# A change to a kernel

A Trainium2 kernel in raw Bass. Each change is traced through the code before it is run; then its result is given, and at the end why.

## The inputs

From the reference program:

~~~python
D_MODEL = 1024
BATCH = 1
SEQ = 512
DEPTH = 1
DEC_BATCH = 8
DEC_SEQ = 16
PAST_LEN = 1024
CHUNK = 64
CONV_W = 4
LRU_WIDTH = 1024
LRU_HEADS = 8
LRU_BLOCK = LRU_WIDTH // LRU_HEADS
LRU_C = 8.0
D_INNER = 2 * D_MODEL
SSD_HEAD_DIM = 64
SSD_HEADS = D_INNER // SSD_HEAD_DIM
SSD_GROUPS = 4
HEADS_PER_GROUP = SSD_HEADS // SSD_GROUPS
D_STATE = 128
SSD_CONV_DIM = D_INNER + 2 * SSD_GROUPS * D_STATE
N_BRANCH = 2
FFN_DIM = 2816
EPS = 1e-6
IN_COLS = 2 * LRU_WIDTH + D_INNER + SSD_CONV_DIM + SSD_HEADS + N_BRANCH * D_MODEL
kernel_name = 'hybrid_rglru_ssd_macaron_stream_step'
~~~

The reference program's inputs, by name, type and shape:

~~~text
x_prompt: float32 [1, 512, 1024]
x_sample: float32 [8, 16, 1024]
state_lru_conv: float32 [1, 8, 3, 1024]
state_lru_h: float32 [1, 8, 1024]
state_ssd_conv: float32 [1, 8, 3, 3072]
state_ssd_h: float32 [1, 8, 32, 64, 128]
norm_ffn1_g: float32 [1, 1024]
ffn1_w_up: float32 [1, 1024, 5632]
ffn1_w_down: float32 [1, 2816, 1024]
norm_mix_g: float32 [1, 1024]
w_in: float32 [1, 1024, 9248]
b_gate: float32 [1, 2048]
lru_conv_w: float32 [1, 4, 1024]
lru_conv_b: float32 [1, 1024]
lru_w_rg: float32 [1, 8, 128, 128]
lru_b_rg: float32 [1, 1024]
lru_w_ig: float32 [1, 8, 128, 128]
lru_b_ig: float32 [1, 1024]
lru_lambda: float32 [1, 1024]
ssd_conv_w: float32 [1, 4, 3072]
ssd_conv_b: float32 [1, 3072]
ssd_dt_bias: float32 [1, 32]
ssd_A_log: float32 [1, 32]
ssd_D: float32 [1, 32]
ssd_norm_g: float32 [1, 2048]
w_br_lru: float32 [1, 1024, 1024]
w_br_ssd: float32 [1, 2048, 1024]
w_out: float32 [1, 1024, 1024]
norm_ffn2_g: float32 [1, 1024]
ffn2_w_up: float32 [1, 1024, 5632]
ffn2_w_down: float32 [1, 2816, 1024]
norm_final_g: float32 [1024]
~~~

## The kernel

This version passes the check below. Parts that the changes do not touch are left out, as marked.

~~~python
from contextlib import ExitStack
import concourse.bass as bass
from concourse import mybir
F32 = mybir.dt.float32
F32R = mybir.dt.float32r
ACT = mybir.ActivationFunctionType
ALU = mybir.AluOpType
P = 128
D_MODEL = 1024
SEQ, DEC_B, DEC_L = 512, 8, 16
TOK = SEQ + DEC_B * DEC_L
HALF = TOK // 2
KT = D_MODEL // P
NT = TOK // P
FFN = 2816
FFN_GROUPS = [8, 8, 6]
HEADS, HD, NS = 32, 64, 128
GROUPS, HPG = 4, 8
PAIRS = HPG // 2
D_INNER = 2048
CONV_TILES = KT + 24
COL_GATE, COL_Z, COL_XBC, COL_DT, COL_MIX = 1024, 2048, 4096, 7168, 7200
HIST = 3
EXT_P = HIST + SEQ
EXT = EXT_P + DEC_B * (HIST + DEC_L)
TAIL = HIST * (1 + DEC_B)
EPS = 1e-6
TINY = 1e-30
GELU_C, GELU_A = 0.7978845608028654, 0.044715
UP_UNITS = [2 * n for n in FFN_GROUPS]
FFN_UNITS = sum(UP_UNITS) + 8 * len(FFN_GROUPS)
PRE_OUTS = 2 + 2 * NT
U_FFN1, O_FFN1 = 0, PRE_OUTS
U_LRU, O_LRU = U_FFN1 + FFN_UNITS, O_FFN1 + FFN_UNITS
U_DT, O_DT = U_LRU + 2 * KT, O_LRU + 2 * KT
GRP_UNITS, GRP_OUTS = 18, 30
UG_Z, UG_MIX, UG_BR = 6, 10, 14
OG_Z = 6
OG_MIX = (10, 15, 20, 21)
OG_OLD, OG_NEW = (11, 16), (13, 18)
OG_BR = 22
U_GRP, O_GRP = U_DT + 1, O_DT + 1
U_MRG, O_MRG = U_GRP + GROUPS * GRP_UNITS, O_GRP + GROUPS * GRP_OUTS
O_TAIL, TAIL_OUTS = O_MRG + KT, 5
U_OUT, O_OUT = U_MRG + KT, O_TAIL + TAIL_OUTS
U_FFN2, O_FFN2 = U_OUT + KT, O_OUT + KT
U_END, O_FIN = U_FFN2 + FFN_UNITS, O_FFN2 + FFN_UNITS
V_SCW, V_SCB, V_LCB = 0, 96, 120
V_LCW, V_BR, V_BI, V_LAM, V_NF1, V_NMIX, V_NF2, V_SNG, V_BG = (128 + x for x in (0, 32, 40, 48, 56, 64, 72, 80, 96))
V_SET1 = 112
SQ_FFN1, SQ_MIX, SQ_GRP, SQ_FFN2 = 0, KT, 2 * KT, 2 * KT + GROUPS * PAIRS
LV_P, LV_Q, LV_LA, LV_IX, LV_V, LV_U0, LV_AH, LV_U1, LV_A0, LV_SCAN, LV_Y = range(1, 12)
LV = 11
LA_G2, LA_TR, LA_TI, LA_TG, LA_A, LA_T2, LA_A2, LA_SQ = range(1, 9)
LA = 8
SA_BT, SA_L, SA_ES = 1, 2, 3
SA = 3
SV_CBM, SV_XD, SV_XDD, SV_G, SV_T1, SV_T2, SV_H0, SV_H1, SV_Y = range(1, 10)
SV, SV_Y_LAST = 9, 7
SV_GRP = 4 * SV + SV_Y_LAST
SP_XT, SP_CB, SP_SEG, SP_YD, SP_E, SP_YO, SP_ST = range(1, 8)
SP, SP_GRP = 7, 4 * 7 + 6
DT_V, DT_A = 16, 8
N_PARAMS, N_CONST = 17, 18
SEMAPHORES = """const xin0 xin1 xin2 xin3 xin4 params w_in0 w_in1 w_hi_done w_lo_done out_ready out_free
# ... lines 66 to 70 left out
def feature_tile(buf, i):
    return buf[:, bass.ds(i, 1), :].rearrange("p o n -> p (o n)")
def halves(ap):
    return ap.rearrange("p (h c) -> p h c", h=2)
def sampled(ap):
    return ap.rearrange("p (b c) -> p b c", b=DEC_B)
def layer(nc, x_prompt, x_sample, state_lru_conv, state_lru_h, state_ssd_conv, state_ssd_h,
# ... lines 78 to 84 left out
    with ctx:
        def sb(stack, name, shape, dt=F32):
            return stack.enter_context(nc.sbuf_tensor(name, shape, dt))
        s = {n: ctx.enter_context(nc.semaphore(n)) for n in SEMAPHORES}
# ... lines 89 to 181 left out
        pu = [ctx.enter_context(nc.psum_tensor(f"pu{i}", [P, 2, 512], F32)) for i in range(2)]
        pn = [ctx.enter_context(nc.psum_tensor(f"pn{i}", [P, 2, 512], F32)) for i in range(2)]
        x_spill = nc.dram_tensor("x_spill", [P, KT * TOK], F32, kind="Internal").ap()
        e_spill = nc.dram_tensor("e_spill", [HEADS, TOK], F32, kind="Internal").ap()
        gate_spill = nc.dram_tensor("gate_spill", [KT, P, 2 * TOK], F32, kind="Internal").ap()
        gate_buf = (rtmp[:, :], ext[:, HIST:HIST + TOK], ext[:, HIST:HIST + TOK], rtmp[:, :])
        def v(col, n=1):
            return vec[:, bass.ds(col, n)]
        def out(o):
            return pu[o % 2][:, :, 0:HALF]
        FFNS = ((U_FFN1, O_FFN1, 0, ffn1_w_up[0], ffn1_w_down[0]),
                (U_FFN2, O_FFN2, 22, ffn2_w_up[0], ffn2_w_down[0]))
        W_IN = w_in[0]
# ... lines 195 to 197 left out
        def ffn_plan(u, o, ci):
            for gi, n in enumerate(FFN_GROUPS):
                yield gi, n, u, o, ci, u + 2 * n, o + 2 * n
                u, o, ci = u + 2 * n + KT, o + 2 * n + KT, ci + n
        block = ctx.enter_context(nc.Block())
        @block.sync
        def _(sp):
            def load(k, base, per, i, src, nk=KT, wide=False):
                side = (base + k) % 2
                if not (isinstance(i, int) and base + per * i + k < 2):
                    sp.wait_ge(s["w_lo_done"], per * i + (base + k - 1))
                dst = w_raw[:, side, 0:nk, :]
                if wide:
                    dst = w_raw[:, side, :, :].rearrange("p (k two) c -> p k (two c)", two=2)
                sp.dma_start(dst, src).then_inc(s[f"w_in{side}"], 16)
            def cols(w, c, k0=0, nk=KT, width=P):
                return w[k0 * P:(k0 + nk) * P, bass.ds(c, width)].rearrange("(k p) c -> p k c", p=P)
            def load_ffn(u, o, ci, w_up, w_down, first):
                tile0 = 0
                for gi, n, uu, _, _, ud, _ in ffn_plan(u, o, ci):
                    start = 0
                    if first and gi == 0:
                        for k in range(2):
                            load(k, 0, 2, 0, cols(w_up, k * FFN))
                        start = 1
                    with sp.Fori(start, n) as i:
                        for k in range(2):
                            load(k, uu, 2, i, cols(w_up, i * P + (tile0 * P + k * FFN)))
                    with sp.Fori(0, KT // 2) as i:
                        for k in range(2):
                            load(k, ud, 2, i, cols(w_down, i * (2 * P) + k * P, tile0, n), n)
                    tile0 += n
            for t in range(NT):
                src = x_prompt[0, t * P:(t + 1) * P, :] if t < NT - 1 else x_sample.rearrange("b l d -> (b l) d")
                sp.dma_start(x_rows[:, t, :], src).then_inc(s[f"xin{t}"], 16)
            load_ffn(*FFNS[0], True)
            with sp.Fori(0, KT) as j:
                for k in range(2):
                    load(k, U_LRU, 2, j, cols(W_IN, j * P + k * COL_GATE))
            load(0, U_DT, 1, 0, cols(W_IN, COL_DT))
            with sp.Fori(0, GROUPS) as g:
                for k in range(PAIRS):
                    load(k, U_GRP, GRP_UNITS, g, cols(W_IN, g * 512 + (COL_XBC + k * P)))
# ... lines 241 to 247 left out
                for r in range(4):
                    src = w_br_ssd[0][bass.ds(g * 512, 512), 256 * r:256 * (r + 1)].rearrange("(k p) c -> p k c", p=P)
                    load(UG_BR + r, U_GRP, GRP_UNITS, g, src, wide=True)
            sp.wait_ge(s["gate_out"], GROUPS * 64)
            with sp.Fori(1, KT // 2 + 1) as i1:
                for m in range(2):
                    load(m, U_MRG - 2, 2, i1, cols(w_br_lru[0], i1 * 256 + (m * P - 256)))
                for m in range(2):
                    sp.wait_ge(s["mg_v"], i1 * 2 + (m - 1))
                    sp.dma_start(gates[:, m, :], gate_spill[bass.ds(i1 * 2 + (m - 2), 1)].rearrange(
                        "o p t -> p (o t)")).then_inc(s[f"gate_in{m}"], 16)
            with sp.Fori(0, KT // 2) as i:
                for k in range(2):
                    load(k, U_OUT, 2, i, cols(w_out[0], i * 256 + k * P))
            load_ffn(*FFNS[1], False)
            for t in range(NT):
                sp.wait_ge(s["out_free"], O_FIN + t + 1)
# ... lines 265 to 270 left out
        def _(pool):
            steps = [0]
            def chain(ins):
                steps[0] += 1
                ins.then_inc(s["const"], 1)
                pool.wait_ge(s["const"], steps[0])
# ... lines 277 to 289 left out
            for mask, inner in ((sampled(le_mask[:, 1, :]), [[0, DEC_L]]), (sampled(gt_mask[:, 1, :]), [[0, DEC_L]]),
                                (seq_mask[:, :], [])):
                chain(pool.affine_select(out=mask, in_=mask, compare_op=ALU.is_ge, fill=0.0, base=0,
                                         pattern=[[-DEC_L, DEC_B]] + inner, channel_multiplier=1))
                chain(pool.affine_select(out=mask, in_=mask, compare_op=ALU.is_ge, fill=0.0, base=DEC_L - 1,
                                         pattern=[[DEC_L, DEC_B]] + inner, channel_multiplier=-1))
            v4 = sel[:, :, :].rearrange("h q (two p) -> h q two p", two=2)
            chain(pool.affine_select(out=v4, in_=v4, compare_op=ALU.not_equal, fill=1.0, base=0,
                                     pattern=[[-2, PAIRS], [-1, 2], [0, HD]], channel_multiplier=1))
            assert steps[0] == N_CONST, steps
            pool.wait_ge(s["out_free"], O_LRU)
            pool.dma_start(x_spill, resid[:, :, :].rearrange("p k t -> p (k t)")).then_inc(s["spill"], 16)
            pool.memset(ext[:, 0:HIST], 0.0).then_inc(s["hist_in"], 1)
            pool.memset(acc_ssd[:, 0, :], 0.0).then_inc(s["htail_in"], 1)
            pool.memset(acc_ssd[:, 1:KT, :], 0.0).then_inc(s["acc_zero"], 1)
            def history(n, c):
                pool.wait_ge(s["conv"], n * 7 + 1)
                dst = ext[:, EXT_P:EXT].rearrange("p (b c) -> p b c", b=DEC_B)[:, :, 0:HIST]
                src = hist[:, bass.ds(c, 1), :].rearrange("p o (b w) -> p (o b) w", b=DEC_B)
                pool.tensor_copy(dst, src).then_inc(s["hist_in"], 1)
            def last_rows(n, c):
                pool.wait_ge(s["ext_in"], n * 3 + 3)
                dst = tail[:, bass.ds(c, 1), :].rearrange("p o w -> p (o w)")
                pool.tensor_copy(dst[:, 0:HIST], ext[:, SEQ:EXT_P]).then_inc(s["tail_in"], 1)
                src = ext[:, EXT_P:EXT].rearrange("p (b c) -> p b c", b=DEC_B)[:, :, DEC_L:DEC_L + HIST]
                pool.tensor_copy(dst[:, HIST:TAIL].rearrange("p (b w) -> p b w", b=DEC_B), src).then_inc(s["tail_in"], 1)
                pool.wait_ge(s["tail_in"], n * 2 + 2)
            with pool.Fori(0, KT) as j:
                pool.wait_ge(s["gates_mm"], j + 1)
                pool.dma_start(w_gates[:, 0, :], lru_w_rg[0, bass.ds(j, 1)].rearrange("o i j -> i (o j)")).then_inc(s["wg_in"], 16)
                pool.dma_start(w_gates[:, 1, :], lru_w_ig[0, bass.ds(j, 1)].rearrange("o i j -> i (o j)")).then_inc(s["wg_in"], 16)
                history(j, j)
                last_rows(j, j)
                pool.wait_ge(s["lru_v"], j * LV + LV_SCAN)
                dst = h_tail[:, bass.ds(j, 1), :].rearrange("p o b -> p (o b)")
                pool.tensor_copy(dst[:, 0:1], h_seq[:, SEQ - 1:SEQ]).then_inc(s["htail_in"], 1)
                pool.tensor_copy(dst[:, 1:1 + DEC_B], h_seq[:, SEQ + DEC_L - 1:TOK:DEC_L]).then_inc(s["htail_in"], 1)
            pool.wait_ge(s["dt_v"], DT_V)
            pool.wait_ge(s["dt_a"], DT_A)
            pool.dma_start(e_spill, e_row[:, :]).then_inc(s["e_out"], 16)
            pool.wait_ge(s["e_out"], 16)
            with pool.Fori(0, GROUPS) as g:
                pool.wait_ge(s["out_free"], g * GRP_OUTS + O_GRP)
                pool.dma_start(e_g[:, :], e_spill[bass.ds(g * HPG, HPG), :]).then_inc(s["eg_in"], 16)
                with nc.allow_non_contiguous_dma(reason="one number per head"):
                    pool.dma_start(d_g[:, :], ssd_D[0, bass.ds(g * HPG, HPG)].rearrange("(h o) -> h o", o=1)).then_inc(s["eg_in"], 16)
                pool.memset(ht[:, :, :], 0.0).then_inc(s["ht_zero"], 1)
                def load_state(qq):
                    for a in range(2):
                        pool.dma_start(h0[:, a, :, :], h_src[bass.ds(g * PAIRS + (2 * qq + a), 1)].rearrange(
                            "o r b n -> r (o b) n")).then_inc(s["h0_in"], 16)
                load_state(0)
                for q in range(PAIRS + 2):
                    n = g * 6 + (KT + q)
                    c = g * PAIRS + (KT + q) if q < PAIRS else g + (KT + 16 + 4 * (q - PAIRS))
                    history(n, c)
                    last_rows(n, c)
                for t in range(NT):
                    if t > 0:
                        pool.wait_ge(s["ssd_p"], g * SP_GRP + (SP * (t - 1) + SP_SEG))
                    le = le_mask[:, t // (NT - 1), :].unsqueeze(1).to_broadcast([P, HPG, P])
                    for part, dst in ((da_hr, m_hi), (da_lo, m_lo)):
                        col = part[:, t, bass.ds(g * HPG, HPG)]
                        if part is da_hr:
                            col = col.bitcast(F32)
# ... lines 355 to 378 left out
        def _(pe):
            def open_out(o):
                if not (isinstance(o, int) and o < 2):
                    pe.wait_ge(s["out_free"], o - 1)
            def products(dst, side, tiles, hi, lo, ready=None):
                n, at, ins = 3 * len(tiles), 0, None
                for k, c in tiles:
                    if ready:
                        ready(k)
                    for w, a in ((w_hi, hi), (w_hi, lo), (w_lo, hi)):
                        for h in range(2):
                            ins = pe.matmul(dst[:, h, :], w[:, side, c, :], a[:, k, h * HALF:(h + 1) * HALF],
                                            start=(at == 0), stop=(at == n - 1))
                        at += 1
                ins.then_inc(s["out_ready"], 1)
            def unit(ub, ob, per_u, per_o, i, hi, lo, nk=KT, ready=None):
                pe.wait_ge(s["w_lo_done"], i * per_u + (ub + 1))
                open_out(i * per_o + ob)
                products(out(ob), ub % 2, [(t, t) for t in range(nk)], hi, lo, ready)
            def norm_sum(sq_end):
                pe.wait_ge(s["sq_added"], sq_end)
                for h in range(2):
                    ins = pe.matmul(pn[0][:, h, 0:HALF], ones[:, :], rvar[:, h * HALF:(h + 1) * HALF],
                                    start=True, stop=True)
                ins.then_inc(s["sq_summed"], 1)
            def ffn(u, o, ci, sq0):
                norm_sum(sq0 + KT)
                def cut(k):
                    pe.wait_ge(s["xl_done"], sq0 + (k + 1))
                for gi, n, uu, ou, cc, ud, od in ffn_plan(u, o, ci):
                    with pe.Fori(0, n) as i:
                        for k in range(2):
                            unit(uu + k, ou + k, 2, 2, i, act_hi, act_lo,
                                 ready=cut if gi == 0 and k == 0 else None)
                    def hidden(k):
                        if k >= n - 2:
                            pe.wait_ge(s["ff_lo"], cc + (k + 1))
                    with pe.Fori(0, KT // 2) as i:
                        for k in range(2):
                            unit(ud + k, od + k, 2, 2, i, h_hi, h_lo, n, ready=hidden if k == 0 else None)
# ... lines 419 to 441 left out
            norm_sum(SQ_MIX + KT)
            with pe.Fori(0, KT) as j:
                for k in range(2):
                    unit(U_LRU + k, O_LRU + k, 2, 2, j, act_hi, act_lo,
                         ready=(lambda t: pe.wait_ge(s["xl_done"], SQ_MIX + t + 1)) if k == 0 else None)
                pe.wait_ge(s["wg_in"], j * 32 + 32)
                pe.wait_ge(s["conv"], j * 7 + 8)
                for w in range(2):
                    for h in range(2):
                        ins = pe.matmul(pn[w][:, h, 0:HALF], w_gates[:, w, :], xc[:, h * HALF:(h + 1) * HALF],
                                        start=True, stop=True)
                ins.then_inc(s["gates_mm"], 1)
            unit(U_DT, O_DT, 1, 1, 0, act_hi, act_lo)
# ... lines 455 to 464 left out
            pe.matmul(pn[1][:, 1, 0:(NT - 1) * HEADS], ones[:, :],
                      da_col[:, 0:NT - 1, :].rearrange("p t h -> p (t h)"),
                      start=True, stop=True).then_inc(s["dt_p"], 1)
            pe.wait_ge(s["dt_a"], DT_A)
            with pe.Fori(0, GROUPS) as g:
                def grp_unit(k, nk=KT):
                    unit(U_GRP + k, O_GRP + k, GRP_UNITS, GRP_OUTS, g, act_hi, act_lo)
                def sv(t, step):
                    pe.wait_ge(s["ssd_v"], g * SV_GRP + (SV * t + step))
                def scores(t):
# ... lines 475 to 483 left out
                    pe.matmul(pn[0][:, 1, P:2 * P], xf[:, PAIRS, tile], xf[:, PAIRS + 1, tile],
                              start=True, stop=True).then_inc(s["ssd_p"], 1)
                    pe.wait_ge(s["m_built"], g * (2 * NT) + (2 * t + 2))
                    if t == 0:
# ... lines 488 to 498 left out
                def inner(t):
                    sv(t, SV_G)
                    for h in range(HPG):
                        r = HD * (h % 2)
                        ins = pe.matmul(pn[0][r:r + HD, 0, (h // 2) * P:(h // 2 + 1) * P], xd[:, h, :], lmat[:, h, :],
                                        start=True, stop=True)
                    ins.then_inc(s["ssd_p"], 1)
                    for q in range(PAIRS):
                        ins = pe.matmul(pn[1][:, 0, q * P:(q + 1) * P], sel[:, q, :], e_g[:, t * P:(t + 1) * P],
                                        start=True, stop=True)
                    ins.then_inc(s["ssd_p"], 1)
                def gate_unit(f):
                    unit(U_GRP + UG_MIX + f, O_GRP + OG_MIX[f], GRP_UNITS, GRP_OUTS, g, act_hi, act_lo)
# ... lines 512 to 522 left out
                for t in range(NT - 1):
# ... lines 524 to 536 left out
                    pe.matmul(pn[1][:, 1, :], b_tok[:, :], xdd[:, :, :].rearrange("p h d -> p (h d)"),
                              start=True, stop=True).then_inc(s["ssd_p"], 1)
                sv(NT - 2, SV_H1)
                for q in range(PAIRS):
# ... lines 541 to 546 left out
                for qq in range(2):
# ... lines 548 to 554 left out
                    for a in range(2):
                        q = 2 * qq + a
                        pe.wait_ge(s["out_free"], g * GRP_OUTS + (O_GRP + OG_OLD[qq] + a + 1))
                        for b in range(DEC_B):
                            c = SEQ + b * DEC_L
                            ins = pe.matmul(pn[0][:, 1, q * P + b * DEC_L:q * P + (b + 1) * DEC_L], h0_t[:, a, b, :],
                                            xf[:, PAIRS + 1, c:c + DEC_L], start=True, stop=True)
                    if qq == 1:
                        ins.then_inc(s["ssd_p"], 1)
                    for a in range(2):
# ... lines 565 to 567 left out
                        for b in range(2):
                            ins = pe.matmul(pu[o % 2][:, b, :], xdd[:, 2 * q:2 * q + 2, :].rearrange("p h d -> p (h d)"),
                                            b_seq[:, 4 * b:4 * b + 4, :].rearrange("p b n -> p (b n)"),
                                            start=True, stop=True)
                        ins.then_inc(s["out_ready"], 1)
                    gate_unit(1 + qq)
                norm_sum(g * PAIRS + (SQ_GRP + PAIRS))
                gate_unit(3)
                for r in range(4):
                    pe.wait_ge(s["w_lo_done"], g * GRP_UNITS + (U_GRP + UG_BR + r + 1))
                    for m in range(2):
                        o = O_GRP + OG_BR + 2 * r + m
                        open_out(g * GRP_OUTS + o)
                        products(out(o), (U_GRP + UG_BR + r) % 2, [(k, 2 * k + m) for k in range(PAIRS)], yn_hi, yn_lo,
                                 ready=(lambda k: pe.wait_ge(s["xl_done"], g * PAIRS + (SQ_GRP + k + 1)))
                                 if r == 0 and m == 0 else None)
            with pe.Fori(0, KT // 2) as i:
                for m in range(2):
                    unit(U_MRG + m, O_MRG + m, 2, 2, i, yl_hi, yl_lo,
# ... lines 587 to 597 left out
            ins.then_inc(s["out_ready"], 1)
            with pe.Fori(0, KT // 2) as i:
                for k in range(2):
                    unit(U_OUT + k, O_OUT + k, 2, 2, i, act_hi, act_lo,
# ... lines 602 to 611 left out
        def _(act):
            def cut_weights(u, per, i):
                side = u % 2
                act.wait_ge(s[f"w_in{side}"], i * (8 * per) + 16 * (u // 2 + 1))
                act.activation(w_hi[:, side, :, :], w_raw[:, side, :, :], ACT.Copy).then_inc(s["w_hi_done"], 1)
            def take(u, o, per_u, per_o, i, ahead=True):
                act.wait_ge(s["out_ready"], i * per_o + (o + 1))
                if ahead:
                    cut_weights(u + 2, per_u, i)
            def square_tile(sq, side, src):
                if not (isinstance(sq, int) and sq < 2):
                    act.wait_ge(s["sq_added"], sq - 1)
                act.activation(squares[:, side, :], src, ACT.Square).then_inc(s["sq_done"], 1)
            def norm_rstd(n, scale):
                act.wait_ge(s["sq_summed"], n + 1)
                act.activation(halves(rtmp[:, :]), pn[0][:, :, 0:HALF], ACT.Ln, scale=scale,
                               bias=eps_col[:, 0:1]).then_inc(s["rs_act"], 1)
                act.wait_ge(s["rs_act"], n * 2 + 1)
                act.activation(rstd[:, :], rtmp[:, :], ACT.Exp, scale=-0.5).then_inc(s["rs_act"], 1)
            def norm_cut(sq0, count, hi):
                for k in range(count):
                    act.wait_ge(s["xn_done"], sq0 + (k + 1))
                    act.activation(hi[:, k, :], squares[:, k % 2, :], ACT.Copy).then_inc(s["xh_done"], 1)
            def ffn(u, o, ci, n_norm, sq0, final):
                norm_rstd(n_norm, 1.0 / D_MODEL)
                norm_cut(sq0, KT, act_hi)
                for gi, n, uu, ou, cc, ud, od in ffn_plan(u, o, ci):
                    with act.Fori(0, n) as i:
                        take(uu, ou, 2, 2, i)
                        act.activation(halves(ff_t[:, :]), out(ou), ACT.Tanh, scale=0.5).then_inc(s["ff_th"], 1)
                        take(uu + 1, ou + 1, 2, 2, i)
                        act.wait_ge(s["out_free"], i * 2 + (ou + 2))
                        act.activation(feature_tile(h_hi, i), ff_h[:, :], ACT.Copy).then_inc(s["ff_hi"], 1)
                    last = final and gi == len(FFN_GROUPS) - 1
                    with act.Fori(0, KT // 2 - (1 if last else 0)) as i:
                        for k in range(2):
                            take(ud + k, od + k, 2, 2, i)
                            if gi == len(FFN_GROUPS) - 1 and not final:
                                act.wait_ge(s["out_free"], i * 2 + (od + k + 1))
                                square_tile(i * 2 + (SQ_MIX + k), k, feature_tile(resid, i * 2 + k))
            rows = [(ssd_conv_w[0].rearrange("w (k p) -> (w k) p", p=P), 0, 0),
                    (ssd_conv_b[0].rearrange("(k p) -> k p", p=P), 0, V_SCB),
                    (lru_conv_b[0].rearrange("(k p) -> k p", p=P), 0, V_LCB),
                    (lru_conv_w[0].rearrange("w (k p) -> (w k) p", p=P), 1, V_LCW - 128)]
            for w, c in ((lru_b_rg, V_BR), (lru_b_ig, V_BI), (lru_lambda, V_LAM), (norm_ffn1_g, V_NF1),
                         (norm_mix_g, V_NMIX), (norm_ffn2_g, V_NF2), (ssd_norm_g, V_SNG), (b_gate, V_BG)):
# ... lines 658 to 662 left out
            act.dma_start(h0_rows[:, :], state_lru_h[0]).then_inc(s["params"], 16)
            with nc.allow_non_contiguous_dma(reason="one number per head"):
                act.dma_start(head_vec[:, 0:1], ssd_dt_bias[0].rearrange("(h o) -> h o", o=1)).then_inc(s["params"], 16)
                act.dma_start(head_vec[:, 1:2], ssd_A_log[0].rearrange("(h o) -> h o", o=1)).then_inc(s["params"], 16)
            assert len(rows) + 5 == N_PARAMS
            act.wait_ge(s["const"], N_CONST)
            cut_weights(0, 2, 0)
            cut_weights(1, 2, 0)
            lam = vec[:, V_LAM:V_LAM + KT]
            act.wait_ge(s["start_v"], 1)
            act.activation(lam_t[:, 0, :], lam, ACT.Abs).then_inc(s["start_a"], 1)
            act.wait_ge(s["start_a"], 1)
            act.activation(lam_t[:, 1, :], lam_t[:, 0, :], ACT.Exp, scale=-1.0).then_inc(s["start_a"], 1)
            act.wait_ge(s["start_v"], 2)
            act.activation(lam_t[:, 3, :], lam_t[:, 2, :], ACT.Ln).then_inc(s["start_a"], 1)
            act.wait_ge(s["out_free"], 2 * NT)
            for k in range(KT):
                square_tile(SQ_FFN1 + k, k % 2, resid[:, k, :])
            ffn(U_FFN1, O_FFN1, 0, 0, SQ_FFN1, False)
            norm_rstd(1, 1.0 / D_MODEL)
            norm_cut(SQ_MIX, KT, act_hi)
            def to_ext(o, per_o, i, n):
                act.wait_ge(s["hist_in"], n + 2)
                act.activation(ext[:, HIST:HIST + HALF], pu[o % 2][:, 0, 0:HALF], ACT.Copy).then_inc(s["ext_in"], 1)
                act.activation(ext[:, HIST + HALF:EXT_P], pu[o % 2][:, 1, 0:SEQ - HALF], ACT.Copy).then_inc(s["ext_in"], 1)
                act.activation(ext[:, EXT_P:EXT].rearrange("p (b c) -> p b c", b=DEC_B)[:, :, HIST:],
                               sampled(pu[o % 2][:, 1, SEQ - HALF:HALF]), ACT.Copy).then_inc(s["ext_in"], 1)
            with act.Fori(0, KT) as j:
                def lv(step):
                    act.wait_ge(s["lru_v"], j * LV + step)
                def la(step):
                    act.wait_ge(s["lru_a"], j * LA + step)
                take(U_LRU, O_LRU, 2, 2, j)
                to_ext(O_LRU, 2, j, j)
                take(U_LRU + 1, O_LRU + 1, 2, 2, j)
                act.activation(halves(g_2[:, :]), out(O_LRU + 1), ACT.Square).then_inc(s["lru_a"], 1)
                act.wait_ge(s["gates_mm"], j + 2)
                act.activation(halves(t_r[:, :]), pn[0][:, :, 0:HALF], ACT.Tanh, scale=0.5,
                               bias=v(j + V_BR)).then_inc(s["lru_a"], 1)
                act.activation(halves(t_i[:, :]), pn[1][:, :, 0:HALF], ACT.Tanh, scale=0.5,
                               bias=v(j + V_BI)).then_inc(s["lru_a"], 1)
                lv(LV_Q)
                act.activation(g_t[:, :], g_q[:, :], ACT.Tanh, scale=GELU_C).then_inc(s["lru_a"], 1)
                lv(LV_LA)
                act.activation(l_a[:, :], t_r[:, :], ACT.Exp).then_inc(s["lru_a"], 1)
                act.activation(l_t2[:, :], t_r[:, :], ACT.Tanh).then_inc(s["lru_a"], 1)
                la(LA_A)
                act.activation(l_a2[:, :], l_a[:, :], ACT.Square).then_inc(s["lru_a"], 1)
                lv(LV_V)
                act.activation(l_u[:, :], l_t2[:, :], ACT.Sqrt, scale=-1.0).then_inc(s["lru_a"], 1)
            take(U_DT, O_DT, 1, 1, 0)
            act.wait_ge(s["out_free"], O_DT + 1)
            act.activation(dt_e[:, :], dt_x[:, :], ACT.Abs).then_inc(s["dt_a"], 1)
            act.wait_ge(s["dt_a"], 1)
            act.activation(dt_e[:, :], dt_e[:, :], ACT.Exp, scale=-1.0).then_inc(s["dt_a"], 1)
            act.activation(head_vec[:, 2:3], head_vec[:, 1:2], ACT.Exp).then_inc(s["dt_a"], 1)
            act.wait_ge(s["dt_v"], 1)
            act.activation(dt_l[:, :], dt_w[:, :], ACT.Ln).then_inc(s["dt_a"], 1)
            act.wait_ge(s["dt_v"], 12)
            act.activation(e_row[:, :], e_row[:, :], ACT.Exp).then_inc(s["dt_a"], 1)
            act.wait_ge(s["dt_v"], 14)
            act.activation(da_hr[:, :, :], da_col[:, :, :], ACT.Copy).then_inc(s["dt_a"], 1)
            act.wait_ge(s["dt_p"], 2)
            act.activation(dd_col[:, :, :].rearrange("p t h -> p (t h)"), pn[1][:, 0, 0:NT * HEADS], ACT.Exp).then_inc(s["dt_a"], 1)
            act.activation(e_tot[:, :, :].rearrange("p t h -> p (t h)"), pn[1][:, 1, 0:(NT - 1) * HEADS], ACT.Exp).then_inc(s["dt_a"], 1)
            with act.Fori(0, GROUPS) as g:
                def silu_z(q):
                    k = UG_Z + q
                    take(U_GRP + k, O_GRP + k, GRP_UNITS, GRP_OUTS, g)
                    act.wait_ge(s["out_free"], g * GRP_OUTS + (O_GRP + k))
                    act.activation(halves(rtmp[:, :]), out(O_GRP + k), ACT.Tanh, scale=0.5).then_inc(s["z_th"], 1)
                def gate(f):
                    m, kind = divmod(f, 2)
                    o = O_GRP + OG_MIX[f]
                    take(U_GRP + UG_MIX + f, o, GRP_UNITS, GRP_OUTS, g)
                    act.wait_ge(s["out_free"], g * GRP_OUTS + o)
                    if f > 0:
                        act.wait_ge(s["gate_out"], g * 64 + 16 * f)
                    act.activation(halves(gate_buf[f]), out(o), ACT.Tanh, scale=0.5,
                                   bias=v(g * 2 + (V_BG + kind * KT + m))).then_inc(s["gate_th"], 1)
                def gate_store(f):
                    m, kind = divmod(f, 2)
                    act.wait_ge(s["out_free"], g * GRP_OUTS + (O_GRP + OG_MIX[f] + 1))
                    act.dma_start(gate_spill[bass.ds(g * 2 + m, 1), :, kind * TOK:(kind + 1) * TOK].rearrange(
                        "o p t -> p (o t)"), gate_buf[f]).then_inc(s["gate_out"], 16)
                for k in range(PAIRS + 2):
                    take(U_GRP + k, O_GRP + k, GRP_UNITS, GRP_OUTS, g)
                    to_ext(O_GRP + k, GRP_OUTS, g, g * 6 + (KT + k))
                    act.wait_ge(s["conv"], g * 42 + (7 * (KT + k + 1) + 1))
                    act.activation(rtmp[:, :], xf[:, k, :], ACT.Tanh).then_inc(s["xb_th"], 1)
# ... lines 753 to 787 left out
                for r in range(4):
                    take(U_GRP + UG_BR + r, O_GRP + OG_BR + 2 * r + 1, GRP_UNITS, GRP_OUTS, g)
                act.wait_ge(s["gate_out"], g * 64 + 64)
            act.wait_ge(s["out_free"], O_MRG)
            for k in range(KT):
                act.activation(yl_hi[:, k, :], resid[:, k, :], ACT.Copy).then_inc(s["yl_hi_done"], 1)
            with act.Fori(0, KT // 2) as i:
                for m in range(2):
                    take(U_MRG + m, O_MRG + m, 2, 2, i)
                    act.wait_ge(s["mg_v"], i * 2 + (m + 3))
                    act.activation(feature_tile(act_hi, i * 2 + m), feature_tile(resid, i * 2 + m),
                                   ACT.Copy).then_inc(s["mh_done"], 1)
            with act.Fori(0, KT // 2) as i:
                for k in range(2):
                    take(U_OUT + k, O_OUT + k, 2, 2, i)
                    act.wait_ge(s["out_free"], i * 2 + (O_OUT + k + 1))
                    square_tile(i * 2 + (SQ_FFN2 + k), k, feature_tile(resid, i * 2 + k))
            ffn(U_FFN2, O_FFN2, 22, 2 + GROUPS, SQ_FFN2, True)
            for t in range(NT):
                act.wait_ge(s["out_ready"], O_FIN + t + 1)
# ... lines 808 to 814 left out
        def _(dve):
            def stt(dst, a, scalar, b, op0, op1):
                return dve.scalar_tensor_tensor(out=dst, in0=a, scalar=scalar, in1=b, op0=op0, op1=op1)
            def cut_weights(u, per, i):
                side = u % 2
                dve.wait_ge(s["w_hi_done"], i * per + (u + 1))
                dve.tensor_tensor(w_lo[:, side, :, :], w_raw[:, side, :, :], w_hi[:, side, :, :].bitcast(F32),
                                  ALU.subtract).then_inc(s["w_lo_done"], 1)
            def take(u, o, per_u, per_o, i, ahead=True):
                if ahead:
                    cut_weights(u + 2, per_u, i)
                dve.wait_ge(s["out_ready"], i * per_o + (o + 1))
            def clear_sum(n):
                dve.memset(rvar[:, :], 0.0).then_inc(s["sq_clear"], 1)
                dve.wait_ge(s["sq_clear"], n + 1)
            def add_square(sq, side):
                dve.wait_ge(s["sq_done"], sq + 1)
                dve.tensor_tensor(rvar[:, :], rvar[:, :], squares[:, side, :], ALU.add).then_inc(s["sq_added"], 1)
                dve.wait_ge(s["sq_added"], sq + 1)
            def norm(n, sq0, src, count, scale, gain, hi, lo):
                var, r, t = rvar[:, :], rstd[:, :], rtmp[:, :]
                def step(j, ins):
                    ins.then_inc(s["rs_step"], 1)
                    dve.wait_ge(s["rs_step"], n * 4 + j)
# ... lines 839 to 844 left out
                def rest(k):
                    dve.wait_ge(s["xh_done"], sq0 + (k + 1))
                    dve.tensor_tensor(lo[:, k, :], squares[:, k % 2, :], hi[:, k, :].bitcast(F32),
                                      ALU.subtract).then_inc(s["xl_done"], 1)
# ... lines 849 to 855 left out
            def ffn(u, o, ci, n_norm, sq0, gain, final):
                norm(n_norm, sq0, resid, KT, 1.0 / D_MODEL, lambda k: gain + k, act_hi, act_lo)
                for gi, n, uu, ou, cc, ud, od in ffn_plan(u, o, ci):
                    with dve.Fori(0, n) as i:
                        take(uu, ou, 2, 2, i)
                        dve.wait_ge(s["ff_th"], i + (cc + 1))
                        stt(halves(ff_a[:, :]), halves(ff_t[:, :]), 1.0, out(ou), ALU.add, ALU.mult).then_inc(s["out_free"], 1)
                        take(uu + 1, ou + 1, 2, 2, i)
                        dve.wait_ge(s["out_free"], i * 2 + (ou + 1))
                        dve.tensor_tensor(halves(ff_h[:, :]), halves(ff_a[:, :]), out(ou + 1), ALU.mult).then_inc(s["out_free"], 1)
                        dve.wait_ge(s["ff_hi"], i + (cc + 1))
                        dve.tensor_tensor(feature_tile(h_lo, i), ff_h[:, :], feature_tile(h_hi, i).bitcast(F32),
                                          ALU.subtract).then_inc(s["ff_lo"], 1)
                    last = final and gi == len(FFN_GROUPS) - 1
                    def down(i, k, ahead=True):
                        take(ud + k, od + k, 2, 2, i, ahead)
                        r = halves(feature_tile(resid, i * 2 + k))
                        stt(r, out(od + k), 0.25, r, ALU.mult, ALU.add).then_inc(s["out_free"], 1)
                        if gi == len(FFN_GROUPS) - 1 and not final:
                            add_square(i * 2 + (SQ_MIX + k), k)
                    if gi == len(FFN_GROUPS) - 1 and not final:
                        clear_sum(1)
                    with dve.Fori(0, KT // 2 - (1 if last else 0)) as i:
                        for k in range(2):
                            down(i, k)
                    if last:
                        for k in range(2):
                            down(KT // 2 - 1, k, False)
            def chained(name, base, ins, j):
                ins.then_inc(s[name], 1)
                dve.wait_ge(s[name], base + j)
# ... lines 887 to 907 left out
            chained("start_v", 0, stt(lt[6], lt[3], TINY, lt[1], ALU.add, ALU.mult), 5)
            chained("start_v", 0, dve.tensor_tensor(lt[6], lt[6], lt[5], ALU.mult), 6)
            chained("start_v", 0, dve.tensor_scalar(lt[7], lam, -1.0, 0.0, ALU.mult, ALU.max), 7)
            chained("start_v", 0, dve.tensor_tensor(lt[7], lt[7], lt[6], ALU.add), 8)
            chained("start_v", 0, dve.tensor_scalar(lru_c[:, :], lt[7], -4.0, None, ALU.mult), 9)
            for n, (a, b) in enumerate(((V_SCW, V_SCB + 24), (V_BR, V_BI + KT), (V_SNG, V_BG + 2 * KT))):
                chained("start_v", 0, dve.tensor_scalar(vec[:, a:b], vec[:, a:b], 0.5, None, ALU.mult), 10 + n)
            clear_sum(0)
            for k in range(KT):
                add_square(SQ_FFN1 + k, k % 2)
            ffn(U_FFN1, O_FFN1, 0, 0, SQ_FFN1, V_NF1, False)
            norm(1, SQ_MIX, resid, KT, 1.0 / D_MODEL, lambda k: V_NMIX + k, act_hi, act_lo)
            dve.wait_ge(s["spill"], 16)
            def convolve(dst, n, per_o, i, o, w, step, bias):
                dve.wait_ge(s["ext_in"], n * 3 + 3)
                es_ = ext[:, EXT_P:EXT].rearrange("p (b c) -> p b c", b=DEC_B)
                dp, ds = dst[:, 0:SEQ], sampled(dst[:, SEQ:TOK])
                dve.tensor_scalar(dp, ext[:, 0:SEQ], v(w), v(bias), ALU.mult, ALU.add).then_inc(s["out_free"], 1)
                dve.tensor_scalar(ds, es_[:, :, 0:DEC_L], v(w), v(bias), ALU.mult, ALU.add).then_inc(s["conv"], 1)
                for k in range(1, 4):
                    if k == 1:
                        dve.wait_ge(s["out_free"], i * per_o + (o + 1))
                    else:
                        dve.wait_ge(s["conv"], n * 7 + (2 * k - 1))
                    stt(dp, ext[:, k:k + SEQ], v(w + step * k), dp, ALU.mult, ALU.add).then_inc(s["conv"], 1)
                    dve.wait_ge(s["conv"], n * 7 + 2 * k)
                    stt(ds, es_[:, :, k:k + DEC_L], v(w + step * k), ds, ALU.mult, ALU.add).then_inc(s["conv"], 1)
            with dve.Fori(0, KT) as j:
                def lv(step):
                    dve.wait_ge(s["lru_v"], j * LV + step)
                def la(step):
                    dve.wait_ge(s["lru_a"], j * LA + step)
                def done(ins):
                    ins.then_inc(s["lru_v"], 1)
                take(U_LRU, O_LRU, 2, 2, j)
                convolve(xc, j, 2, j, O_LRU, j + V_LCW, KT, j + V_LCB)
                take(U_LRU + 1, O_LRU + 1, 2, 2, j)
                la(LA_G2)
                done(dve.tensor_scalar(g_q[:, :], g_2[:, :], GELU_A, 1.0, ALU.mult, ALU.add))
                lv(LV_P)
                done(dve.tensor_tensor(halves(g_q[:, :]), halves(g_q[:, :]), out(O_LRU + 1), ALU.mult))
                la(LA_TI)
                done(dve.tensor_scalar(t_r[:, :], t_r[:, :], 1.0, lru_c[:, bass.ds(j, 1)], ALU.add, ALU.mult))
                done(stt(t_i[:, :], t_i[:, :], 1.0, xc[:, :], ALU.add, ALU.mult))
                la(LA_TG)
                stt(halves(g_t[:, :]), halves(g_t[:, :]), 1.0, out(O_LRU + 1), ALU.add, ALU.mult).then_inc(s["out_free"], 1)
                la(LA_A2)
                done(stt(l_t2[:, :], l_a2[:, :], 1.0, l_t2[:, :], ALU.add, ALU.mult))
                la(LA_SQ)
                done(stt(l_u[:, :], t_i[:, :], 0.5, l_u[:, :], ALU.mult, ALU.mult))
                a0, u0 = l_a[:, SEQ:TOK:DEC_L], l_u[:, SEQ:TOK:DEC_L]
                done(dve.tensor_tensor(l_ah[:, :], a0, h0_lru[:, bass.ds(j, 1), :].rearrange("p o b -> p (o b)"), ALU.mult))
                lv(LV_AH)
                done(dve.tensor_tensor(u0, u0, l_ah[:, :], ALU.add))
                done(dve.memset(a0, 0.0))
                lv(LV_A0)
                dve.wait_ge(s["htail_in"], j * 2 + 1)
                done(dve.tensor_tensor_scan(h_seq[:, :], l_a[:, :], l_u[:, :], 0.0, ALU.mult, ALU.add))
                lv(LV_SCAN)
                dve.wait_ge(s["out_free"], j * 2 + (O_LRU + 2))
                done(stt(feature_tile(resid, j), g_t[:, :], 0.5, h_seq[:, :], ALU.mult, ALU.mult))
            take(U_DT, O_DT, 1, 1, 0)
            dve.tensor_scalar(halves(dt_x[:, :]), out(O_DT)[0:HEADS], head_vec[:, 0:1], None, ALU.add).then_inc(s["out_free"], 1)
            dve.wait_ge(s["dt_a"], 3)
            chained("dt_v", 0, dve.tensor_scalar(dt_w[:, :], dt_e[:, :], 1.0, None, ALU.add), 1)
            dve.wait_ge(s["dt_a"], 4)
            chained("dt_v", 0, dve.tensor_scalar(dt_w[:, :], dt_w[:, :], -1.0, TINY, ALU.add, ALU.add), 2)
            chained("dt_v", 0, dve.reciprocal(dt_w[:, :], dt_w[:, :]), 3)
            chained("dt_v", 0, stt(dt_l[:, :], dt_l[:, :], TINY, dt_e[:, :], ALU.add, ALU.mult), 4)
            chained("dt_v", 0, dve.tensor_tensor(dt_l[:, :], dt_l[:, :], dt_w[:, :], ALU.mult), 5)
            chained("dt_v", 0, stt(dt_row[:, :], dt_x[:, :], 0.0, dt_l[:, :], ALU.max, ALU.add), 6)
            chained("dt_v", 0, dve.tensor_scalar(head_vec[:, 3:4], head_vec[:, 2:3], -1.0, None, ALU.mult), 7)
            chained("dt_v", 0, dve.tensor_scalar(da_row[:, :], dt_row[:, :], head_vec[:, 3:4], None, ALU.mult), 8)
            chained("dt_v", 0, dve.memset(keep[:, :], 1.0), 9)
            chained("dt_v", 0, dve.memset(keep[:, 0:SEQ:P], 0.0), 10)
            chained("dt_v", 0, dve.memset(keep[:, SEQ:TOK:DEC_L], 0.0), 11)
            chained("dt_v", 0, dve.tensor_tensor_scan(e_row[:, :], keep[:, :], da_row[:, :], 0.0, ALU.mult, ALU.add), 12)
            dve.wait_ge(s["dt_p"], 1)
            chained("dt_v", 0, dve.tensor_copy(dt_col[:, :, :].rearrange("p t h -> p (t h)"), pn[0][:, 0, 0:NT * HEADS]), 13)
            chained("dt_v", 0, dve.tensor_copy(da_col[:, :, :].rearrange("p t h -> p (t h)"), pn[0][:, 0, NT * HEADS:2 * NT * HEADS]), 14)
            dve.wait_ge(s["dt_a"], DT_A)
            chained("dt_v", 0, dve.tensor_tensor(da_lo[:, :, :], da_col[:, :, :], da_hr[:, :, :].bitcast(F32), ALU.subtract), 15)
            chained("dt_v", 0, dve.tensor_tensor(dd_col[:, :, :], dd_col[:, :, :], dt_col[:, :, :], ALU.mult), 16)
            with dve.Fori(0, GROUPS) as g:
                def done(ins):
                    ins.then_inc(s["ssd_v"], 1)
                def sp_(t, step):
                    dve.wait_ge(s["ssd_p"], g * SP_GRP + (SP * t + step))
                def sa(t, step):
                    dve.wait_ge(s["ssd_a"], g * (SA * NT) + (SA * t + step))
                def sv(t, step):
                    dve.wait_ge(s["ssd_v"], g * SV_GRP + (SV * t + step))
                def per_head(ap):
                    return ap.unsqueeze(2).to_broadcast([P, HPG, HD])
                def silu_z(q):
                    k = UG_Z + q
                    take(U_GRP + k, O_GRP + k, GRP_UNITS, GRP_OUTS, g)
                    dve.wait_ge(s["z_th"], g * PAIRS + (q + 1))
                    stt(halves(sz[:, q, :]), halves(rtmp[:, :]), 1.0, out(O_GRP + k), ALU.add, ALU.mult).then_inc(s["out_free"], 1)
                def gate(f):
                    take(U_GRP + UG_MIX + f, O_GRP + OG_MIX[f], GRP_UNITS, GRP_OUTS, g)
                    dve.wait_ge(s["gate_th"], g * 4 + (f + 1))
                    dve.tensor_scalar(gate_buf[f], gate_buf[f], 1.0, None, ALU.add).then_inc(s["out_free"], 1)
                for k in range(PAIRS + 2):
                    take(U_GRP + k, O_GRP + k, GRP_UNITS, GRP_OUTS, g)
                    c = g * PAIRS + k if k < PAIRS else g + (16 + 4 * (k - PAIRS))
                    convolve(xf[:, k, :], g * 6 + (KT + k), GRP_OUTS, g, O_GRP + k, c + V_SCW, 24, c + V_SCB)
                    dve.wait_ge(s["xb_th"], g * 6 + (k + 1))
                    stt(xf[:, k, :], rtmp[:, :], 1.0, xf[:, k, :], ALU.add, ALU.mult).then_inc(s["xb_out"], 1)
# ... lines 1017 to 1097 left out
            dve.wait_ge(s["yl_lo_done"], KT)
            with dve.Fori(0, KT // 2) as i:
                for m in range(2):
                    dve.wait_ge(s[f"gate_in{m}"], i * 16 + 16)
# ... lines 1102 to 1141 left out
_INS = ['x_prompt', 'x_sample', 'state_lru_conv', 'state_lru_h', 'state_ssd_conv', 'state_ssd_h',
# ... lines 1143 to 1146 left out
_OUTS = [(1, SEQ, D_MODEL), (DEC_B, DEC_L, D_MODEL),
         (1, 1, HIST, D_MODEL), (1, 1, D_MODEL), (1, 1, HIST, 24 * P), (1, 1, HEADS, HD, NS),
         (1, DEC_B, HIST, D_MODEL), (1, DEC_B, D_MODEL), (1, DEC_B, HIST, 24 * P), (1, DEC_B, HEADS, HD, NS)]
def kernel(**inputs):
# ... lines 1151 to 1156 left out
    for name in _INS:
        a = _np.ascontiguousarray(inputs[name])
        arrays[f"in_{name}_dram"] = a
        args.append(nc.dram_tensor(f"in_{name}_dram", a.shape, _mybir.dt.from_np(a.dtype), kind="ExternalInput").ap())
    for i, shape in enumerate(_OUTS):
        args.append(nc.dram_tensor(f"out_{i}_dram", shape, _mybir.dt.float32, kind="ExternalOutput").ap())
# ... lines 1163 to 1166 left out
~~~

## The check

Each version is built for the chip and then run in the instruction-level simulator with its race detector on. The run must end, and the outputs must be finite and agree with the reference within bounds. A version can fail by a data race, a semaphore race, a deadlock, NaN or inf, wrong values, a read of memory that it has not written, or a refusal by the build. The simulator fills memory that was never written with NaN and refuses most reads of bytes that still belong to an earlier tile. The race detector takes semaphore waits and drains, with what follows from them, as order. Queue order serves between TensorE's matmuls and transposes, except in the row-tile case below; on another engine it does not order a compute instruction's write after an earlier compute instruction's read, whatever the distance. It also counts as data races, when nothing orders them, two engines on one PSUM bank and 32-partition quadrant, reads included; two matmuls from different row tiles of one tiling mode into one bank and quadrant; and two Pool instructions in which different Q7 cores both read or both write the same 16 partitions, the cores being counted from each operand's start partition. A wait on an engine's compute instruction covers its earlier compute instructions. Most reads of SBUF or PSUM bytes last written under another tensor's name are refused, padding included.

## Change 1, to the kernel above

~~~diff
--- before.py
+++ after.py
@@ -314,16 +314,22 @@
                 src = ext[:, EXT_P:EXT].rearrange("p (b c) -> p b c", b=DEC_B)[:, :, DEC_L:DEC_L + HIST]
                 pool.tensor_copy(dst[:, HIST:TAIL].rearrange("p (b w) -> p b w", b=DEC_B), src).then_inc(s["tail_in"], 1)
                 pool.wait_ge(s["tail_in"], n * 2 + 2)
-            with pool.Fori(0, KT) as j:
+            def lru_front(j):
                 pool.wait_ge(s["gates_mm"], j + 1)
                 pool.dma_start(w_gates[:, 0, :], lru_w_rg[0, bass.ds(j, 1)].rearrange("o i j -> i (o j)")).then_inc(s["wg_in"], 16)
                 pool.dma_start(w_gates[:, 1, :], lru_w_ig[0, bass.ds(j, 1)].rearrange("o i j -> i (o j)")).then_inc(s["wg_in"], 16)
                 history(j, j)
                 last_rows(j, j)
+            def lru_tails(j):
                 pool.wait_ge(s["lru_v"], j * LV + LV_SCAN)
                 dst = h_tail[:, bass.ds(j, 1), :].rearrange("p o b -> p (o b)")
                 pool.tensor_copy(dst[:, 0:1], h_seq[:, SEQ - 1:SEQ]).then_inc(s["htail_in"], 1)
                 pool.tensor_copy(dst[:, 1:1 + DEC_B], h_seq[:, SEQ + DEC_L - 1:TOK:DEC_L]).then_inc(s["htail_in"], 1)
+            lru_front(0)
+            with pool.Fori(0, KT - 1) as j:
+                lru_front(j + 1)
+                lru_tails(j)
+            lru_tails(KT - 1)
             pool.wait_ge(s["dt_v"], DT_V)
             pool.wait_ge(s["dt_a"], DT_A)
             pool.dma_start(e_spill, e_row[:, :]).then_inc(s["e_out"], 16)
@@ -687,13 +693,14 @@
                 act.activation(ext[:, HIST + HALF:EXT_P], pu[o % 2][:, 1, 0:SEQ - HALF], ACT.Copy).then_inc(s["ext_in"], 1)
                 act.activation(ext[:, EXT_P:EXT].rearrange("p (b c) -> p b c", b=DEC_B)[:, :, HIST:],
                                sampled(pu[o % 2][:, 1, SEQ - HALF:HALF]), ACT.Copy).then_inc(s["ext_in"], 1)
-            with act.Fori(0, KT) as j:
+            def lru_front(j):
+                take(U_LRU, O_LRU, 2, 2, j)
+                to_ext(O_LRU, 2, j, j)
+            def lru_head(j, last=False):
                 def lv(step):
                     act.wait_ge(s["lru_v"], j * LV + step)
                 def la(step):
                     act.wait_ge(s["lru_a"], j * LA + step)
-                take(U_LRU, O_LRU, 2, 2, j)
-                to_ext(O_LRU, 2, j, j)
                 take(U_LRU + 1, O_LRU + 1, 2, 2, j)
                 act.activation(halves(g_2[:, :]), out(O_LRU + 1), ACT.Square).then_inc(s["lru_a"], 1)
                 act.wait_ge(s["gates_mm"], j + 2)
@@ -708,8 +715,14 @@
                 act.activation(l_t2[:, :], t_r[:, :], ACT.Tanh).then_inc(s["lru_a"], 1)
                 la(LA_A)
                 act.activation(l_a2[:, :], l_a[:, :], ACT.Square).then_inc(s["lru_a"], 1)
+                if not last:
+                    lru_front(j + 1)
                 lv(LV_V)
                 act.activation(l_u[:, :], l_t2[:, :], ACT.Sqrt, scale=-1.0).then_inc(s["lru_a"], 1)
+            lru_front(0)
+            with act.Fori(0, KT - 1) as j:
+                lru_head(j)
+            lru_head(KT - 1, True)
             take(U_DT, O_DT, 1, 1, 0)
             act.wait_ge(s["out_free"], O_DT + 1)
             act.activation(dt_e[:, :], dt_x[:, :], ACT.Abs).then_inc(s["dt_a"], 1)
@@ -932,15 +945,16 @@
                     stt(dp, ext[:, k:k + SEQ], v(w + step * k), dp, ALU.mult, ALU.add).then_inc(s["conv"], 1)
                     dve.wait_ge(s["conv"], n * 7 + 2 * k)
                     stt(ds, es_[:, :, k:k + DEC_L], v(w + step * k), ds, ALU.mult, ALU.add).then_inc(s["conv"], 1)
-            with dve.Fori(0, KT) as j:
+            def lru_front(j):
+                take(U_LRU, O_LRU, 2, 2, j)
+                convolve(xc, j, 2, j, O_LRU, j + V_LCW, KT, j + V_LCB)
+            def lru_head(j, last=False):
                 def lv(step):
                     dve.wait_ge(s["lru_v"], j * LV + step)
                 def la(step):
                     dve.wait_ge(s["lru_a"], j * LA + step)
                 def done(ins):
                     ins.then_inc(s["lru_v"], 1)
-                take(U_LRU, O_LRU, 2, 2, j)
-                convolve(xc, j, 2, j, O_LRU, j + V_LCW, KT, j + V_LCB)
                 take(U_LRU + 1, O_LRU + 1, 2, 2, j)
                 la(LA_G2)
                 done(dve.tensor_scalar(g_q[:, :], g_2[:, :], GELU_A, 1.0, ALU.mult, ALU.add))
@@ -953,6 +967,9 @@
                 stt(halves(g_t[:, :]), halves(g_t[:, :]), 1.0, out(O_LRU + 1), ALU.add, ALU.mult).then_inc(s["out_free"], 1)
                 la(LA_A2)
                 done(stt(l_t2[:, :], l_a2[:, :], 1.0, l_t2[:, :], ALU.add, ALU.mult))
+                if not last:
+                    lv(LV_IX)
+                    lru_front(j + 1)
                 la(LA_SQ)
                 done(stt(l_u[:, :], t_i[:, :], 0.5, l_u[:, :], ALU.mult, ALU.mult))
                 a0, u0 = l_a[:, SEQ:TOK:DEC_L], l_u[:, SEQ:TOK:DEC_L]
@@ -966,6 +983,10 @@
                 lv(LV_SCAN)
                 dve.wait_ge(s["out_free"], j * 2 + (O_LRU + 2))
                 done(stt(feature_tile(resid, j), g_t[:, :], 0.5, h_seq[:, :], ALU.mult, ALU.mult))
+            lru_front(0)
+            with dve.Fori(0, KT - 1) as j:
+                lru_head(j)
+            lru_head(KT - 1, True)
             take(U_DT, O_DT, 1, 1, 0)
             dve.tensor_scalar(halves(dt_x[:, :]), out(O_DT)[0:HEADS], head_vec[:, 0:1], None, ALU.add).then_inc(s["out_free"], 1)
             dve.wait_ge(s["dt_a"], 3)
~~~

### Trace

1. Hunks in the diff's order.
   - Pool: the LRU trip is split into `lru_front` (w_gates DMAs, `history`, `last_rows`; semaphores gates_mm, wg_in, conv, hist_in, ext_in, tail_in) and `lru_tails` (h_seq to h_tail; lru_v, htail_in). The order becomes front(0), then front(j+1), tails(j) for j = 0..6, then tails(7).
   - ScalarE: `take(U_LRU...)` and `to_ext` move into `lru_front(j)`.
   - ScalarE: `lru_front(j + 1)` is issued after the l_a2 Square and before `lv(LV_V)` and Sqrt. The loop runs 7 trips, then `lru_head(7, True)`.
   - VectorE: `take(U_LRU...)` and `convolve(xc, ...)` move into `lru_front`.
   - VectorE: `lv(LV_IX)` and `lru_front(j + 1)` are placed between the LV_V step and `la(LA_SQ)`; the loop is again 7 trips plus a last head.

2. Pool counts. Trip 0's wait is gates_mm >= 1, and ScalarE waits j + 2 after PE's trip j, so the count is 1 before the loop. The pre-loop increments of gates_mm and conv are in left-out lines; the waits of the passing code fix them at one each. `lru_front(1)` waits gates_mm >= 2, which is PE's gate matmuls of trip 0, so w_gates is overwritten only after it was read. `history(1, 1)` waits conv >= 8, which is 1 + 7, convolution 0 finished. hist_in is then 3, and `to_ext` with n = 1 waits for 3. For j = 7, conv >= 50 = 1 + 49. These agree.

3. Can the new order deadlock? VectorE's scan of trip j waits `htail_in >= j * 2 + 1`, so tails(j-1) must finish, and Pool places front(j) before it. Pool's `last_rows(j)` needs ext_in 3j + 3, made by ScalarE's front(j) inside head j-1 after l_a2, which waits on nothing of scan j. ScalarE's front(j+1) needs out_ready from PE's unit U_LRU + 2j + 2. That needs out_free >= O_LRU + 2j + 1 (first convolve tap of trip j) and w_lo_done for that unit, cut at `take(U_LRU, ..., j)`. ScalarE's front also needs hist_in j + 3, from Pool after tails(j-1), hence after scan j-1, which lies in VectorE's head j-1. VectorE's front(j+1) needs ext_in and w_hi_done from ScalarE's front(j+1). LV_V is issued before VectorE's front and Sqrt after ScalarE's front, so neither waits on the other backwards. No cycle appears, for j = 0, 3 or 6.

4. Do out_free and weight cuts keep their order? In VectorE's head 0, g_t's stt makes out_free O_LRU + 2; only then does front(1) issue its first tap, making O_LRU + 3. Its k = 1 wait is `i * 2 + O_LRU + 1` with i = 1, O_LRU + 3. The cuts run as units U_LRU + 2, +3, +4, +5, the same sequence on both engines. O_LRU = 12 + 68 = 80, so the x branch stays in pu[0] and the gate branch in pu[1]. PE's next write to pu[1] waits for O_LRU + 2j + 2, after all of g_2's, g_q's and g_t's reads. That closes.

5. Early rewrite of xc and ext. Convolution j+1 now overwrites xc inside head j. Its readers are PE's gate matmuls and VectorE's `stt(t_i..., xc)`. PE's read precedes gates_mm j + 2, which ScalarE waits for before t_r, and `la(LA_TI)` brings that to VectorE. The VectorE read is step LV_IX = 4, and the added `lv(LV_IX)` waits for it. ext is overwritten after hist_in j + 3, which follows convolution j and Pool's own tail_in wait. Both are covered.

6. PSUM pn[0] and pn[1]. PE's gate matmuls of j+1 wait `conv >= (j+1) * 7 + 8`; convolution j+1 now lies after `la(LA_A2)` of head j, which covers ScalarE's reads into t_r and t_i of trip j. No bank conflict arises.

7. What else did the convolution's old position order? Before, all of VectorE's trip j came before convolution j+1, so PE's gates_mm for j+1 implied that trip's reads were finished. Now the steps from LV_U0 on lie after convolution j+1. They read l_t2's successor l_u, t_i, l_a, h_seq and g_t. Each has to be checked against ScalarE's writes in head j+1.
   - g_t: ScalarE writes it after `lv(LV_Q)`, count (j+1)*11 + 2, which includes LV_Y of trip j. Ordered.
   - l_a and l_t2: written after `lv(LV_LA)`, (j+1)*11 + 3. Ordered. l_u is written still later.
   - t_r: its last readers are ScalarE's own Exp and Tanh, and `lv(LV_V)`, reached through VectorE's `la(LA_A2)`, covers them.
   - t_i: read by `stt(l_u[:, :], t_i[:, :], 0.5, l_u[:, :], ...)`, step LV_U0 = 6, after front(j+1). Written by ScalarE's Tanh from pn[1] after only `gates_mm >= j + 3` in head j+1.

8. Is there another path ordering trip 0's LV_U0 before the t_i write of trip 1? ScalarE's waits after `lv(LV_V)` (lru_v >= 5) and Sqrt are the following.
   - `take(U_LRU + 1, ..., 1)`: out_ready O_LRU + 4. PE's unit needs out_free >= O_LRU + 2 and w_lo_done U_LRU + 4, the latter cut at VectorE's `take(U_LRU + 1, ..., 0)`. Both precede LV_U0.
   - its weight cut for unit U_LRU + 5: the load waits w_lo_done >= U_LRU + 4, again earlier than LV_U0.
   - gates_mm >= 3: PE needs wg_in 64, from Pool's front(1), which precedes tails(0) and so waits on no scan of trip 0; and conv >= 15, the end of convolution 1, which VectorE issues before `la(LA_SQ)` and LV_U0.

   A wait on VectorE's conv covers instructions up to convolution 1, not the later stt. So the Tanh into t_i of trip 1 and VectorE's read of t_i of trip 0 are unordered. The overview of the Trainium skill says the engines run in parallel and synchronise only through semaphores.

9. Are they the same bytes? Both lines name `t_i[:, :]`, a two-dimensional tensor with no trip index, and the names do not change between trips. The declaration is in left-out lines, but an identical access gives identical bytes. The pair recurs for every j from 0 to 6, the last with `lru_head(7, True)`.

10. Remaining places: the last head with integer j = 7 uses `bass.ds(7, 1)` and plain wait values, and skips its front. lru_v totals stay 11 per trip, lru_a 8, htail_in 2, so `take(U_DT...)` starts from the same counts. Expressions such as (j+1)*7 resemble `n * 3 + 3` with n = g*6 + c, already in use.

11. Weighing: counts, deadlock, PSUM and the xc rewrite hold. One missing order remains, the rewrite of t_i by ScalarE in trip j+1 against VectorE's LV_U0 read of trip j. It holds on every schedule as an unordered pair, and the detector works from wait order, so it is met already at j = 0. The expected outcome is a data race on t_i; wrong values would be only a possible consequence of it.

Verdict before the run: it fails with a data race (chance of passing: 5 in 100).

### Result

The version failed with a data race.

~~~text
RaceCondition: Single-core race (core 0)
WRITE(t_i) without proper synchronization with prior op READ(t_i) which is DVE instruction #270, but this WRITE is only synchronized with DVE instructions through #269.
Prior Instruction I-6238 : DVE TensorScalarPtr wait:S[lru_a]>=R[DVE_tmp_6235] out=[dt.float32@l_u_set:[[640, 128], [1, 640]]] in=[dt.float32@t_i_set:[[640, 128], [1, 640]], 0.5, dt.float32@l_u_set:[[640, 128], [1, 640]]] op0=AluOpType.mult reverse0=False op1=AluOpType.mult reverse1=False apply_transpose=False is_tensor_scalar_addr=False is_scalar_tensor_tensor=True is_tensor_tensor_scan=False negate_second_output=False  update:S[lru_v]++1
Current Instruction I-4859 : ACT Activation out=[dt.float32@t_i_set:[[640, 128], [1, 640]]] in=[dt.float32@pn1_set:[[1024, 128], [512, 2], [1, 320]], dt.float32@vec_set:R[Activation_tmp_4857][[240, 128], [1, 1]], 0.5, 0] func=ActivationFunctionType.Tanh  update:S[lru_a]++1
~~~

## Trying a fix

Steps 7 and 8 found this fault. DVE #270, instruction I-6238, is the LV_U0 `stt` that reads `t_i`; I-4859 is the Tanh from pn1, which is ordered only through DVE #269. The repair tried here makes ScalarE wait on `lru_v` past LV_U0 of the previous trip.

~~~diff
--- before.py
+++ after.py
@@ -705,4 +705,5 @@
                 act.activation(halves(g_2[:, :]), out(O_LRU + 1), ACT.Square).then_inc(s["lru_a"], 1)
                 act.wait_ge(s["gates_mm"], j + 2)
+                lv(0)
                 act.activation(halves(t_r[:, :]), pn[0][:, :, 0:HALF], ACT.Tanh, scale=0.5,
                                bias=v(j + V_BR)).then_inc(s["lru_a"], 1)
~~~

`lv(0)` waits for lru_v >= j * 11, the count after LV_Y of trip j-1, so LV_U0 is covered; at j = 0 the value is 0, where -5 would be needed for LV_U0 alone. VectorE's rest of trip j-1 needs only the Sqrt and Pool's tails(j-2), both earlier, so no deadlock is added. ScalarE's `lv(LV_Q)` already requires more soon after. The remaining risk is a second race that the first one hid. Chance of passing: 90 in 100.

The patched version passed the check.

The run confirms that `lv(0)` cures the fault and that no further fault stops the check; the patched version was not run on a chip. The wait orders more than needed: it runs to LV_Y, not LV_U0, and holds back the Tanh into `t_r` too. That Tanh can no longer overlap VectorE's product, scan and last step of the trip before. The early convolution stays. No other printed place needs mending.

## Why change 1 failed

The deciding rule comes from the check: between engines, order is semaphore waits and drains, and what follows from them. In the passing kernel the convolution of trip j+1 followed the whole of VectorE's trip j, so the `gates_mm` wait covered the read as well. The Trainium skill's overview calls unsynchronised concurrent access to the same memory a real hazard, so the result on a chip could be wrong too, although no chip run is shown.

The trace in hindsight. The forecast was right, and steps 7 and 8 decided it: `gates_mm >= 3` reaches only `conv >= 15`, "which VectorE issues before `la(LA_SQ)` and LV_U0".

Step 2 inferred the initial `gates_mm` and `conv` counts from the printed waits, since the increments are in left-out lines. Step 9 noted that the declaration of `t_i` is left out; the message prints one `t_i_set` for both accesses. The findings of steps 3, 5 and 6 on deadlock, xc and PSUM are supported by the patched version, which passes with one added wait.

To carry over. When a producer for the next trip is moved ahead of the tail of the current one, list each buffer that the tail still reads or writes, and check whether the next conflicting access by another engine was ordered only through that producer's semaphore.
